# Softmax normalisation in the window attention moved from the vector engine to the scalar engine

A Trainium2 kernel in raw Bass, reviewed for correctness before it was run.

## The reference

~~~python
import jax, jax.numpy as jnp
from jax import lax
import numpy as np
D_MODEL = 1024
BATCH = 1
SEQ = 512
DEPTH = 2
CHUNK = 64
N_META = 16
HEAD_DIM = 64
N_Q_HEADS = D_MODEL // HEAD_DIM
N_KV_HEADS = N_Q_HEADS // 4
GROUP = N_Q_HEADS // N_KV_HEADS
WINDOW = 128
WINDOW_CHUNKS = WINDOW // CHUNK
CONV_CH = D_MODEL
CONV_K = 31
D_FF = ((8 * D_MODEL // 3 + 127) // 128) * 128
Q_W = N_Q_HEADS * HEAD_DIM
KV_W = N_KV_HEADS * HEAD_DIM
P_IN = 2 * CONV_CH + Q_W + 2 * KV_W + 2 * D_MODEL
EPS = 1e-6
NEG = -1e30
kernel_name = "hybrid_conformer_swa_sink_meta"
def rms_norm(x, g):
    xf = x.astype(jnp.float32)
    y = xf * lax.rsqrt(jnp.mean(xf * xf, axis=-1, keepdims=True) + EPS)
    return (y * g.astype(jnp.float32)).astype(x.dtype)
def layer_norm(x, g, b):
    xf = x.astype(jnp.float32)
    mu = jnp.mean(xf, axis=-1, keepdims=True)
    var = jnp.mean(jnp.square(xf - mu), axis=-1, keepdims=True)
    y = (xf - mu) * lax.rsqrt(var + EPS)
    return (y * g.astype(jnp.float32) + b.astype(jnp.float32)).astype(x.dtype)
def swiglu(h, w_in, w_out):
    gu = h @ w_in
    gate, up = gu[..., :D_FF], gu[..., D_FF:]
    return (jax.nn.silu(gate) * up) @ w_out
def conv_module(u_in, conv_w, conv_b, ln_g, ln_b, w_proj):
    a, b = u_in[..., :CONV_CH], u_in[..., CONV_CH:]
    u = a * jax.nn.sigmoid(b)
    u = lax.conv_general_dilated(
        u, conv_w[:, None, :], window_strides=(1,), padding=[(CONV_K - 1, 0)],
        dimension_numbers=("NWC", "WIO", "NWC"), feature_group_count=CONV_CH) + conv_b
    u = jax.nn.silu(layer_norm(u, ln_g, ln_b))
    return u @ w_proj
def _shift_chunks(t, s):
    if s == 0:
        return t
    return jnp.concatenate([jnp.zeros_like(t[:, :s]), t[:, :-s]], axis=1)
def _sink_softmax(s, sink):
    sink_b = jnp.broadcast_to(sink.astype(jnp.float32), s.shape[:-1] + (1,))
    p = jax.nn.softmax(jnp.concatenate([s, sink_b], axis=-1), axis=-1)
    return p[..., :-1]
def window_sink_attention(q, k, v, sinks):
    B, L = q.shape[0], q.shape[1]
    n_chunks = (L - N_META) // CHUNK
    scale = HEAD_DIM ** -0.5
    sink = sinks.reshape(N_KV_HEADS, GROUP)[..., None, None]
    km, vm = k[:, :N_META], v[:, :N_META]
    qr = q[:, N_META:].reshape(B, n_chunks, CHUNK, N_KV_HEADS, GROUP, HEAD_DIM)
    kr = k[:, N_META:].reshape(B, n_chunks, CHUNK, N_KV_HEADS, HEAD_DIM)
    vr = v[:, N_META:].reshape(B, n_chunks, CHUNK, N_KV_HEADS, HEAD_DIM)
    shifts = list(range(WINDOW_CHUNKS - 1, -1, -1))
    meta_b = lambda t: jnp.broadcast_to(t[:, None], (B, n_chunks) + t.shape[1:])
    keys = jnp.concatenate([meta_b(km)] + [_shift_chunks(kr, s) for s in shifts], axis=2)
    vals = jnp.concatenate([meta_b(vm)] + [_shift_chunks(vr, s) for s in shifts], axis=2)
    cidx = jnp.arange(n_chunks)
    valid = jnp.concatenate(
        [jnp.ones((n_chunks, N_META), bool)]
        + [jnp.broadcast_to((cidx >= s)[:, None], (n_chunks, CHUNK)) for s in shifts], axis=1)
    s_r = jnp.einsum("bnqhgd,bnkhd->bnhgqk", qr, keys,
                     preferred_element_type=jnp.float32) * scale
    s_r = jnp.where(valid[None, :, None, None, None, :], s_r, NEG)
    p_r = _sink_softmax(s_r, sink).astype(v.dtype)
    o_r = jnp.einsum("bnhgqk,bnkhd->bnqhgd", p_r, vals).reshape(B, n_chunks * CHUNK, Q_W)
    qm = q[:, :N_META].reshape(B, N_META, N_KV_HEADS, GROUP, HEAD_DIM)
    s_m = jnp.einsum("bqhgd,bkhd->bhgqk", qm, km, preferred_element_type=jnp.float32) * scale
    p_m = _sink_softmax(s_m, sink).astype(v.dtype)
    o_m = jnp.einsum("bhgqk,bkhd->bqhgd", p_m, vm).reshape(B, N_META, Q_W)
    return jnp.concatenate([o_m, o_r], axis=1)
def setup_inputs(seed: int = 0) -> dict:
    key = jax.random.key(seed)
    ks = jax.random.split(key, 24)
    nrm = lambda k, shape, s: jax.random.normal(k, shape, jnp.float32) * s
    gain = lambda k, shape: 1.0 + nrm(k, shape, 0.05)
    return {
        "x": nrm(ks[0], (BATCH, SEQ, D_MODEL), 1.0),
        "meta_tokens": nrm(ks[1], (N_META, D_MODEL), 1.0),
        "ffn1_norm": gain(ks[2], (DEPTH, D_MODEL)),
        "ffn1_w_in": nrm(ks[3], (DEPTH, D_MODEL, 2 * D_FF), D_MODEL ** -0.5),
        "ffn1_w_out": nrm(ks[4], (DEPTH, D_FF, D_MODEL), D_FF ** -0.5),
        "mix_norm": gain(ks[5], (DEPTH, D_MODEL)),
        "w_in": nrm(ks[6], (DEPTH, D_MODEL, P_IN), D_MODEL ** -0.5),
        "gate_bias": nrm(ks[7], (DEPTH, 2 * D_MODEL), 0.02),
        "conv_w": nrm(ks[8], (DEPTH, CONV_K, CONV_CH), CONV_K ** -0.5),
        "conv_b": nrm(ks[9], (DEPTH, CONV_CH), 0.02),
        "conv_ln_g": gain(ks[10], (DEPTH, CONV_CH)),
        "conv_ln_b": nrm(ks[11], (DEPTH, CONV_CH), 0.02),
        "conv_w_out": nrm(ks[12], (DEPTH, CONV_CH, D_MODEL), CONV_CH ** -0.5),
        "q_norm": gain(ks[13], (DEPTH, HEAD_DIM)),
        "k_norm": gain(ks[14], (DEPTH, HEAD_DIM)),
        "attn_sinks": nrm(ks[15], (DEPTH, N_Q_HEADS), 0.5),
        "attn_w_out": nrm(ks[16], (DEPTH, Q_W, D_MODEL), Q_W ** -0.5),
        "w_out": nrm(ks[17], (DEPTH, D_MODEL, D_MODEL), D_MODEL ** -0.5),
        "ffn2_norm": gain(ks[18], (DEPTH, D_MODEL)),
        "ffn2_w_in": nrm(ks[19], (DEPTH, D_MODEL, 2 * D_FF), D_MODEL ** -0.5),
        "ffn2_w_out": nrm(ks[20], (DEPTH, D_FF, D_MODEL), D_FF ** -0.5),
    }
def reference(x, meta_tokens, ffn1_norm, ffn1_w_in, ffn1_w_out, mix_norm, w_in, gate_bias,
              conv_w, conv_b, conv_ln_g, conv_ln_b, conv_w_out, q_norm, k_norm, attn_sinks,
              attn_w_out, w_out, ffn2_norm, ffn2_w_in, ffn2_w_out):
    B = x.shape[0]
    meta = jnp.broadcast_to(meta_tokens[None].astype(x.dtype), (B, N_META, D_MODEL))
    h_res = jnp.concatenate([meta, x], axis=1)
    L = h_res.shape[1]
    o_conv = 2 * CONV_CH
    o_q = o_conv + Q_W
    o_k = o_q + KV_W
    o_v = o_k + KV_W
    for i in range(DEPTH):
        h_res = h_res + 0.5 * swiglu(rms_norm(h_res, ffn1_norm[i]), ffn1_w_in[i], ffn1_w_out[i])
        h = rms_norm(h_res, mix_norm[i])
        proj = h @ w_in[i]
        y_a = conv_module(proj[..., :o_conv], conv_w[i], conv_b[i], conv_ln_g[i],
                          conv_ln_b[i], conv_w_out[i])
        q = rms_norm(proj[..., o_conv:o_q].reshape(B, L, N_Q_HEADS, HEAD_DIM), q_norm[i])
        k = rms_norm(proj[..., o_q:o_k].reshape(B, L, N_KV_HEADS, HEAD_DIM), k_norm[i])
        v = proj[..., o_k:o_v].reshape(B, L, N_KV_HEADS, HEAD_DIM)
        y_b = window_sink_attention(q, k, v, attn_sinks[i]) @ attn_w_out[i]
        gates = jax.nn.sigmoid(proj[..., o_v:] + gate_bias[i])
        merged = gates[..., :D_MODEL] * y_a + gates[..., D_MODEL:] * y_b
        h_res = h_res + merged @ w_out[i]
        h_res = h_res + 0.5 * swiglu(rms_norm(h_res, ffn2_norm[i]), ffn2_w_in[i], ffn2_w_out[i])
    return h_res[:, N_META:]
_drawn_inputs = setup_inputs
def setup_inputs(seed=0):
    import zlib
    import numpy as np
    out = dict(_drawn_inputs(seed))
    spreads = {}
    factors = {'gate_bias': 8.0,
     'conv_b': 3.191,
     'conv_ln_b': 6.589,
     'q_norm': 8.0,
     'k_norm': 8.0,
     'attn_sinks': 8.0}
    for name, (base, spread) in spreads.items():
        noise = np.random.default_rng([zlib.crc32(name.encode()), seed]).standard_normal(out[name].shape)
        drawn = base * np.exp(spread * noise) if base else spread * noise
        out[name] = __import__('jax').numpy.asarray(drawn.astype(out[name].dtype))
    for name, factor in factors.items():
        out[name] = (out[name] * factor).astype(out[name].dtype)
    return out
~~~

## The kernel before

This version passed the check below.

Parts that the change does not touch are left out, as marked.

~~~python
from contextlib import ExitStack
import concourse.bass as bass
from concourse import mybir
F32, F32R = mybir.dt.float32, mybir.dt.float32r
ACT = mybir.ActivationFunctionType
ALU = mybir.AluOpType
AX = mybir.AxisListType
P = 128
DEPTH, D, SEQ, META = 2, 1024, 512, 16
CHUNK, HD, CONV_K = 64, 64, 31
FF = 2816
NT = META + SEQ
NH = NT // 2
LAST = DEPTH - 1
KD, KF = D // P, FF // P
CHUNKS = ((0, 11), (11, KF))
CHUNK_T = 11
BLOCKS = ((0, 6), (6, CHUNK_T))
NB = KD * len(BLOCKS)
STAGES = 2 * DEPTH
KP = KD // 2
NQ, NKV = D // HD, D // HD // 4
GROUPS = NKV
NCH = SEQ // CHUNK
PAD = CHUNK - META
WIN = 2 * CHUNK
NEG = -1e30
EPS = 1e-6
O_B, O_Q = D, 2 * D
O_K = O_Q + NQ * HD
O_V = O_K + NKV * HD
O_GA = O_V + NKV * HD
O_GB = O_GA + D
R_FFN1, R_MIX, R_FFN2, R_CB, R_LG, R_LB, R_GA, R_GB, R_CW = range(9)
ROWS = R_CW + CONV_K
TB_GATE, TB_CONV = R_GA * DEPTH, R_CW * DEPTH
A, B, GA, GB = "a", "b", "ga", "gb"
FILL = [
# ... lines 39 to 43 left out
CONSTS = 5
GB_N = 11
TAPS = (9, 8, 7, 6, 7, 8, 3, 7, 4, 5, 8)
LATE = 9
U_SLOTS = 4
LN_SUMS = 2 * KD - 1
B_MIX = 0
B_ATT = B_MIX + GROUPS * GB_N
B_CONV, B_MO = B_ATT + KD, B_ATT + 2 * KD
NBLK = B_MO + KD
T_MIX, T_ATT, T_CONV, T_MO = B_MIX, B_ATT, B_CONV, B_MO
MIX_UNITS = (6, 4, 0, 2)
WHOLE = range(B_CONV, B_CONV + KD)
SLOT_TURNS = (NBLK - len(WHOLE)) // 4
OUT_UNITS = ((2, 4, 0), (10, 12, 8))
U_A, U_S12, U_S43, U_A22 = (0, 8), (2, 10), (4, 12), (6, 7)
BASE_UNITS, MORE_UNITS = 8, 6
B21, B22, T1, B11, T3, T2, T4 = range(7)
X7_PARTS = 3
PRODUCT = {"P1": (U_A, 0, B11), "P2": (U_A, 1, B21), "P3": (U_S43, 0, B22), "P4": (U_A22, 0, T4),
           "P5": (U_S12, 0, T1), "P6": (U_S12, 1, T2), "P7": (U_S43, 1, T3)}
NPOS = 1 + NCH
SB = 3
NBAT = NPOS // SB
WK = WIN + META
NS = 2 * SB * WK
PW = max(NS, 3 * NT // 2)
MB = 2 * META
MR = SB * MB
STRIP = 32
NSTRIP = P // STRIP
QW = 2 * P
def tap_order():
    order, active, left = [], [0], {j: 0 for j in range(KD)}
    nxt = 1
    while active:
        for j in list(active):
            order.append((j, left[j]))
            left[j] += 1
            if left[j] == CONV_K:
                active.remove(j)
        if nxt < KD and (len(order) >= TAPS[5] + TAPS[6] if nxt == 1 else len(active) < 2):
            active.append(nxt)
            nxt += 1
    return order
ORDER = tap_order()
STEP_OF = {tap: n + 1 for n, tap in enumerate(ORDER)}
def tok0(pos):
# ... lines 92 to 117 left out
REGION = regions()
# ... lines 119 to 142 left out
USED = {key: n + 3 for n, key in enumerate(tensor_order())}
# ... lines 144 to 183 left out
def build(nc, x, params, qk_gain, sinks, pairs, outs6, outs5, mixes, out):
    rows = lambda w: w.rearrange("l (k p) n -> p l k n", p=P)
    ctx = ExitStack()
    with ctx:
        def sb(name, shape, dt=F32, at=ctx):
            return at.enter_context(nc.sbuf_tensor(name, shape, dt))
        def sem(name):
            return ctx.enter_context(nc.semaphore(name))
# ... lines 192 to 249 left out
        po = ctx.enter_context(nc.psum_tensor("po", [P, 4, 512], F32))
        pstat = ctx.enter_context(nc.psum_tensor("pstat", [P, 2, 512], F32))
        ptr = ctx.enter_context(nc.psum_tensor("ptr", [P, 512], F32))
        pov = ctx.enter_context(nc.psum_tensor("pov", [P, 512], F32))
# ... lines 254 to 268 left out
        def slot(s, post=False):
            return bank(po[:, 2 * s:2 * s + 2, :], post)
        def cols(ap, post=False):
            if post:
                return ap[:, META:].rearrange("p (h n) -> p h n", h=1)
# ... lines 274 to 318 left out
        def x7_stage(s):
            return s
        def two(ap):
            return ap.rearrange("p (h n) -> p h n", h=2)
        def two1(ap):
            return ap.rearrange("p k (h n) -> p (k h) n", h=2)
        w_hi, w_neg = [sem(f"w_hi{s}") for s in range(4)], sem("w_neg")
# ... lines 326 to 345 left out
        x_hi, x_sq, x_lo = sem("x_hi"), sem("x_sq"), sem("x_lo")
        acc_done = sem("acc_done")
        stat_ready, std_ready, rms_ready = sem("stat_ready"), sem("std_ready"), sem("rms_ready")
        silu_done = sem("silu_done")
        h_hi, h_lo = sem("h_hi"), sem("h_lo")
        lay = sem("lay")
        qsq_ready, ksq_ready = sem("qsq_ready"), sem("ksq_ready")
        qk_stat, q_stat = sem("qk_stat"), sem("q_stat")
        qstd_ready, kstd_ready, v_ready = sem("qstd_ready"), sem("kstd_ready"), sem("v_ready")
        q_turned, halves_zero = sem("q_turned"), sem("halves_zero")
        qrms_ready, krms_ready, kn_ready = sem("qrms_ready"), sem("krms_ready"), sem("kn_ready")
        kn_dup = sem("kn_dup")
        tanh_done, u_ready = sem("tanh_done"), sem("u_ready")
        s_ready, mask_done, m_ready = sem("s_ready"), sem("mask_done"), sem("m_ready")
        max_step, neg_step = sem("max_step"), sem("neg_step")
        exp_done, p_ready = sem("exp_done"), sem("p_ready")
        tr_ready, pt_ready, pv_done = sem("tr_ready"), sem("pt_ready"), sem("pv_done")
        o_hi, o_lo = sem("o_hi"), sem("o_lo")
        conv_step = sem("conv_step")
        den_step, lay0 = sem("den_step"), sem("lay0")
        ln_acc, ln_mu, ln_d, ln_sq, ln_var = (sem(f"ln_{n}") for n in ("acc", "mu", "d", "sq", "var"))
        ln_std, ln_r, ln_y, ln_silu, ln_hi, ln_lo = (
            sem(f"ln_{n}") for n in ("std", "r", "y", "silu", "hi", "lo"))
        mg_sum, mg_hi, mg_lo = (sem(f"mg_{n}") for n in ("sum", "hi", "lo"))
        fin_out = sem("fin_out")
        block = ctx.enter_context(nc.Block())
        def tile(l, n):
            return l * NBLK + n
        def norm(l, which):
            return l * 3 + which
        def lead(l):
            return 1 if l == LAST else 0
        def batch(l, g, b):
            return (l * GROUPS + g) * NBAT + b
        def metas_from(l, b):
            return max(lead(l) - b * SB, 0)
        def o_from(l, b):
# ... lines 383 to 386 left out
        def _(sp):
# ... lines 388 to 444 left out
            for m in range(KD):
                sp.wait_ge(res_done, (STAGES * len(CHUNKS) - 1) * KD + m + 1)
                sp.dma_start(out[:, m, :], resid[:, m, META:]).then_inc(fin_out, 16)
            sp.wait_ge(fin_out, 16 * KD)
        @block.gpsimd
# ... lines 450 to 502 left out
        def _(act):
# ... lines 504 to 507 left out
            def neg(l, n):
# ... lines 509 to 511 left out
                if n in WHOLE:
                    act.wait_ge(cw_in[s], turn * 16)
                    func(mix_units(hi_units, n), mix_units(f32_units, n), ACT.Copy).then_inc(cw_hi, 1)
                    return
                act.wait_ge(w_hi[s], turn * 16)
                func(mix_units(lo_units, n), mix_units(hi_units, n).bitcast(F32), ACT.Copy, scale=-1.0)\
                    .then_inc(w_neg, 1)
            def base_hi(j):
# ... lines 520 to 522 left out
                hi = units(hi_units, U_A[REGION[j]], 2)
                func(hi, raw[:, j % 2, KP:3 * KP, :], ACT.Copy).then_inc(a_hi, 1)
                if j < 2:
                    return
                act.wait_ge(a_hi, j + 1)
                func(units(lo_units, U_A[REGION[j]], 2), hi.bitcast(F32), ACT.Copy, scale=-1.0).then_inc(a_neg, 1)
            def base22_hi(j):
                act.wait_ge(raw22_in[j % 2], 16 * (j // 2 + 1))
                if freed(j, "A22"):
                    act.wait_ge(blk_used, freed(j, "A22"))
                hi = units(hi_units, U_A22[REGION[j]], 1)
                func(hi, raw[:, j % 2, 0:KP, :], ACT.Copy).then_inc(a22_hi, 1)
                if j == 0:
                    return
# ... lines 537 to 543 left out
            def out_hi(s, c, m):
# ... lines 545 to 547 left out
                act.wait_ge(ob_in[m % 3], 16 * out_load(s, c, m))
                func(units(hi_units, u, 2)[:, 0:k, :], units(f32_units, u, 2)[:, 0:k, :], ACT.Copy).then_inc(ob_hi, 1)
            def copy_e1(j):
                act.wait_ge(blk_used, USED["P1", j])
                act.wait_ge(c12_taken, j)
                if j % KF == 0:
                    act.wait_ge(t_step, 4 * KP * (j // KF + 1) - 2)
                func(scratch(j)[4], x_bank(j), ACT.Copy).then_inc(e1_done, 1)
            def copy_e5(j):
                act.wait_ge(blk_used, USED["P5", j])
                act.wait_ge(c22_taken, j)
                func(scratch(j)[3], z_bank(j), ACT.Copy).then_inc(e5_done, 1)
            def copy_e6(j):
                act.wait_ge(blk_used, USED["P6", j])
                act.wait_ge(c11_taken, j + 1)
                func(scratch(j)[4], x_bank(j), ACT.Copy).then_inc(e6_done, 1)
            def silu(j):
                act.wait_ge(gate_done, 2 * j + 2)
                act.wait_ge(h_done, j)
                func(scratch(j)[1], scratch(j)[0], ACT.Silu).then_inc(silu_done, 1)
            def inner_hi(j):
                act.wait_ge(h_done, j + 1)
                a, w = of_pair(j)
                func(hh[:, chunk_of(j)[2], a:a + 2 * w], scratch(j)[2], ACT.Copy, scale=-1.0).then_inc(h_hi, 1)
            def x7_parts(l, which, s, m, gain):
                n = norm(l, which)
# ... lines 574 to 581 left out
                func(tmp[:, 3 * w:5 * w] if odd else tmp[:, 6 * w:8 * w], resid[:, m, a:], ACT.Identity,
                     scale=gain).then_inc(b_done, 1)
                if odd:
                    act.wait_ge(b_done, s * KD + m + 1)
                    n = 2 if s else 4
                    if s == 0:
                        act.wait_ge(t_step, 4 * k + 1)
                    func(x7h[:, kp, 0:n * w], tmp[:, 3 * w:(3 + n) * w], ACT.Copy).then_inc(x7_hi, n // 2)
                if s == 0 and m > 3:
                    act.wait_ge(sq_used, m - 3)
                func(sq_m[:, m % 2, a:] if s else first_sq(m), resid[:, m, a:], ACT.Square).then_inc(x_sq, 1)
                if odd:
                    act.wait_ge(t_step, 4 * k + 4)
                    func(x7h[:, kp, 4 * w:7 * w], tmp[:, 0:3 * w], ACT.Copy).then_inc(x7_hi, 1)
                elif s:
                    act.wait_ge(t_step, 4 * k + 1)
                    func(x7h[:, kp, 2 * w:4 * w], tmp[:, 5 * w:7 * w], ACT.Copy).then_inc(x7_hi, 1)
            def x_parts(l, which, m, s, gain):
                act.wait_ge(acc_done, (norm(l, which) - 1) * (KD + 2) + m + 1)
                xm = resid[:, m, :]
                func(xh[:, m, :], xm, ACT.Identity, scale=gain).then_inc(x_hi, 1)
                func(sq_m[:, s, :], xm, ACT.Square).then_inc(x_sq, 1)
            def gain_of(row, m):
# ... lines 605 to 698 left out
            act.wait_ge(const_done, CONSTS)
            func(negm[:, 0, 0:1], eps1[:, :], ACT.Copy).then_inc(pt_ready, 1)
            act.wait_ge(prm_in, 16)
            for m in range(KD):
# ... lines 703 to 709 left out
                    sum_hi(0, 0)
            sum_hi(0, 1)
            base_hi(1)
            def attn_exp(l, g, b, i):
                if b == 0 and i < lead(l):
                    return
                if i == (lead(l) if b == 0 else 0):
                    act.wait_ge(m_ready, (l * GROUPS + g) * NBAT + b + 1)
                for h in range(2):
                    scale, bias = qrms[:, b * SB + i, h:h + 1], negm[:, i, h:h + 1]
                    at = (2 * i + h) * WK
                    func(pw[:, (b + 1) % 2, at:at + WK], score(i, h),
                         ACT.Exp, scale=scale, bias=bias, accum_out=psum[:, i, h:h + 1])
                if i == SB - 1:
                    func(sexp[:, :, :], sdif[:, :, :], ACT.Exp).then_inc(exp_done, 1)
            def take_windows(l, g, b):
                act.wait_ge(tr_ready, 2 * batch(l, g, b) + 1)
                act.wait_ge(pv_done, batch(l, g, b) + 1)
                func(pt[:, 1:, :, :], ptr[:, :].rearrange("p (i h n) -> p i h n", i=2, h=2), ACT.Copy)\
                    .then_inc(pt_ready, 1)
            def take_metas(l, g, b):
                act.wait_ge(tr_ready, 2 * batch(l, g, b) + 2)
                if b:
                    func(pt[:, 0, :, :], ptr[:, 0:2 * P].rearrange("p (h n) -> p h n", h=2), ACT.Copy)
                n = MR - metas_from(l, b) * MB
                func(ptm[0:n, :], ptr[0:n, 2 * P:3 * P], ACT.Copy).then_inc(pt_ready, 1)
            def o_view(ap3, l, b):
                lo_, hi_ = o_from(l, b), tok0(b * SB + SB - 1) + CHUNK
                return ap3[:, :, lo_:hi_], pov[:, 0:384].rearrange("p (j n) -> p j n", j=2)[:, :, 0:hi_ - lo_]
            def take_o(l, g, b):
                act.wait_ge(pv_done, batch(l, g, b) + 2)
                dst, src = o_view(ah[:, 2 * g:2 * g + 2, :], l, b)
                func(dst, src, ACT.Copy).then_inc(o_hi, 1)
            def head_std(l, g):
                act.wait_ge(qk_stat, l * GROUPS + g + 1)
                func(two(t0[0:HD, :]), pstat[0:HD, :, 0:NH], ACT.Sqrt, bias=eps1[0:HD, :],
                     scale=1.0 / HD).then_inc(kstd_ready, 1)
                func(vw[:, :, :], ptr[:, :].rearrange("p (c d) -> p c d", d=HD), ACT.Copy)
                for i in range(SB):
                    a = i * MB
                    func(vz[a:a + META, i, 0, :], pov[a:a + META, 64:64 + HD], ACT.Copy)
                    ins = func(vz[a:a + MB, i, 1, :], pov[a:a + MB, 128:128 + HD], ACT.Copy)
                ins.then_inc(v_ready, 1)
            def query_std(l, g):
                act.wait_ge(q_stat, l * GROUPS + g + 1)
# ... lines 755 to 757 left out
            def fill_tanh(l, g, i):
# ... lines 759 to 762 left out
                if kind == B:
                    func(t1[:, :], t1[:, :], ACT.Tanh, scale=0.5).then_inc(tanh_done, 1)
                else:
                    buf, row = (ga, R_GA) if kind == GA else (gb, R_GB)
# ... lines 767 to 773 left out
            for l in range(DEPTH):
                ffn(l, 0)
                for g in range(GROUPS):
# ... lines 777 to 793 left out
                    act.wait_ge(out_taken, tile(l, T_MIX) + g * GB_N + 2 + 3)
                    func(t0[0:HD, 0:NH], kvp[0:HD, PAD:PAD + NH], ACT.Square)
                    func(t0[HD:P, 0:NH], kvp[0:HD, PAD + NH:], ACT.Square).then_inc(ksq_ready, 1)
                    h(3)
                    head_std(l, g)
                    fill_tanh(l, g, 3)
                    h(4)
                    query_std(l, g)
                    fill_tanh(l, g, 4)
                    h(5)
                    fill_tanh(l, g, 5)
                    for i in range(SB):
                        attn_exp(l, g, 0, i)
                    h(6)
                    fill_tanh(l, g, 6)
                    h(7)
                    take_windows(l, g, 0)
                    fill_tanh(l, g, 7)
                    for i in range(SB):
                        attn_exp(l, g, 1, i)
                    h(8)
                    take_metas(l, g, 0)
                    fill_tanh(l, g, 8)
                    take_o(l, g, 0)
                    attn_exp(l, g, 2, 0)
                    attn_exp(l, g, 2, 1)
                    take_windows(l, g, 1)
                    attn_exp(l, g, 2, 2)
                    h(9)
                    fill_tanh(l, g, 9)
                    take_metas(l, g, 1)
                    h(10)
                    take_o(l, g, 1)
                    fill_tanh(l, g, 10)
                g = GROUPS - 1
                take_windows(l, g, 2)
                take_metas(l, g, 2)
                take_o(l, g, 2)
                def block_hi(n):
                    neg(l, n + 1)
                block_hi(B_ATT + 2)
                block_hi(B_ATT + 3)
                post = l == LAST
                a = first(post)
                for k in range(KD):
                    act.wait_ge(ln_d, l * KD + k + 1)
                    act.wait_ge(ln_acc, l * LN_SUMS + KD - 1 + max(k - 1, 0))
                    func(sq_m[:, k % 2, a:], cv[:, k, a:], ACT.Square).then_inc(ln_sq, 1)
# ... lines 842 to 848 left out
                for k in range(KD):
# ... lines 850 to 852 left out
                    act.wait_ge(ln_silu, l * KD + k + 1)
                    func(xh[:, k, a:], cv[:, k, a:], ACT.Copy).then_inc(ln_hi, 1)
                    if k in (2, 6):
                        block_hi(B_ATT + (7 if k == 2 else 8))
                block_hi(B_ATT + 9)
                for m in range(KD):
                    block_hi(B_CONV + 2 + m)
                    act.wait_ge(mg_sum, l * KD + m + 1)
                    func(mh[:, m, a:], t1[:, a:], ACT.Copy).then_inc(mg_hi, 1)
                j0 = (2 * l + 1) * KF
                for m in range(KD):
# ... lines 864 to 878 left out
        def _(pe):
            mm, tr = nc.tensor.matmul, nc.tensor.transpose
            def products(l, n, out_slot, kt, mh_, ml_, begin=True, last=True, before=None, mid=None,
# ... lines 882 to 899 left out
                if done:
                    ins.then_inc(blk_used, 1)
            def seventh(name, j, bank, begin=True, ks=range(KP), before=None):
                part, at, operand = PRODUCT[name]
# ... lines 904 to 912 left out
                if KP - 1 in ks:
                    ins.then_inc(blk_used, 1)
            def free(l, t):
                pe.wait_ge(out_taken, tile(l, t) + 1)
            def stat(l, which):
                acc = acc_m
                pe.wait_ge(acc_done, norm(l, which) * (KD + 2))
                for h, t, width in pieces(drops(l, which)):
                    ins = mm(pstat[:, h, 0:width], ones[:, :], acc[:, t:t + width], start=True, stop=True)
                ins.then_inc(stat_ready, 1)
            def first_stat(m):
                pe.wait_ge(x_sq, m + 1)
                for h, t, width in pieces(False):
                    ins = mm(pstat[:, h, 0:width], ones[:, :], first_sq(m)[:, t:t + width], start=m == 0,
                             stop=m == KD - 1, skip_group_check=True)
                ins.then_inc(sq_used, 1)
            def x_tile(l, which):
                return lambda k: pe.wait_ge(x_lo, l * KD + k + 1)
# ... lines 931 to 939 left out
            def out_products(s, c, b, ks):
# ... lines 941 to 954 left out
                if size - 1 in ks:
                    ins.then_inc(blk_used, 1)
            def ffn(l, f):
                s, which = 2 * l + f, 2 * f
                for c, (ta, tb) in enumerate(CHUNKS):
# ... lines 960 to 966 left out
                    for j in range(j0, j1):
                        X, Y, Z = x_bank(j), y_bank(j), z_bank(j)
# ... lines 969 to 1038 left out
            def head_stats(l, g):
# ... lines 1040 to 1046 left out
                for c, t in ((64, PAD), (128, PAD + META - MB)):
                    for i in range(SB):
                        ins = mm(pov[i * MB:(i + 1) * MB, c:c + HD], kvp[HD:P, t:t + MB], ident[HD:P, HD:P], start=True,
                                 stop=True)
                ins.then_inc(qk_stat, 1)
            def query_stats(l, g):
                pe.wait_ge(qsq_ready, 2 * (l * GROUPS + g) + 2)
# ... lines 1054 to 1058 left out
                if not lead(l):
                    ins = mm(pov[0:STRIP, QW:QW + P], halves[:, :],
                             qsq[:, 0:CHUNK, :].rearrange("p n j -> p (n j)"), start=True, stop=True)
                ins.then_inc(q_stat, 1)
            def turn_queries(l, g):
                pe.wait_ge(qstd_ready, l * GROUPS + g + 1)
                if not lead(l):
                    tr(ptr[:, QW:QW + STRIP], qt[0:STRIP, QW:], ident[0:STRIP, 0:STRIP])
                for c in range(2):
                    ins = tr(ptr[:, c * P:(c + 1) * P], qt[:, c * P:(c + 1) * P], ident[:, :])
                ins.then_inc(q_turned, 1)
            def scores(l, g, b):
                n = (l * GROUPS + g) * NBAT + b
                if b == 0:
                    pe.wait_ge(kn_dup, 16 * (l * GROUPS + g + 1))
                else:
                    pe.wait_ge(exp_done, n)
                for i in range(lead(l) if b == 0 else 0, SB):
                    pos = b * SB + i
                    q = qb[:, tok0(pos):tok0(pos) + CHUNK, :].rearrange("p n j -> p (n j)")
                    rows_of = [slice(h * HD, (h + 1) * HD) for h in range(2)]
                    for h, r in enumerate(rows_of):
# ... lines 1081 to 1083 left out
                        else:
                            ins = mm(s_meta(i, h), q[r, :], kw[r, 0:META], start=True, stop=True)
                ins.then_inc(s_ready, 1)
            def turn_windows(l, g, b, positions):
                for n, i in enumerate(positions):
                    for h in range(2):
                        at = (2 * i + h) * WK + h * META
                        ins = tr(ptr[:, (2 * n + h) * P:(2 * n + h + 1) * P], pw[:, (b + 1) % 2, at:at + WIN],
                                 ident[:, :])
                return ins
            def turn_later(l, g, b):
                pe.wait_ge(p_ready, batch(l, g, b) + 1)
                pe.wait_ge(pt_ready, 2 * batch(l, g, b) + 1)
                turn_windows(l, g, b, (1, 2)).then_inc(tr_ready, 1)
            def turn_first(l, g, b):
                pe.wait_ge(pt_ready, 2 * batch(l, g, b) + 2)
                if b:
                    turn_windows(l, g, b, (0,))
                i0 = metas_from(l, b)
                tr(ptr[0:MR - i0 * MB, 2 * P:3 * P], pm[:, i0 * MB:], ident[:, :]).then_inc(tr_ready, 1)
            def mix_values(l, g, b):
                pe.wait_ge(pt_ready, 2 * batch(l, g, b) + 3)
                pe.wait_ge(o_lo, batch(l, g, b) + 1)
                i0 = metas_from(l, b)
                n = MR - i0 * MB
                for i in range(i0, SB):
                    pos = b * SB + i
                    w, off = npos(pos), tok0(pos) - o_from(l, b)
                    dst = pov[:, 0:384].rearrange("p (j n) -> p j n", j=2)[:, :, off:off + w]
                    cut = lambda a: a.rearrange("p (n j) -> p j n", j=2)[:, :, 0:w]
                    if pos:
                        for h in range(2):
                            mm(dst[h * HD:(h + 1) * HD], vw[:, pos - 1, :], cut(pt[:, i, h, :]), start=True,
                               stop=False, skip_group_check=True)
                    for h in range(2):
                        ins = mm(dst[h * HD:(h + 1) * HD], vz[0:n, i - i0, h, :], cut(ptm[0:n, :]), start=pos == 0,
                                 stop=True, skip_group_check=True)
                ins.then_inc(pv_done, 1)
            def mixer_in(l):
                for g in range(GROUPS):
                    L = lambda b, gg=g: turn_later(l, gg, b)
                    F = lambda b, gg=g: turn_first(l, gg, b)
                    V = lambda b, gg=g: mix_values(l, gg, b)
                    S = lambda b, gg=g: scores(l, gg, b)
# ... lines 1128 to 1158 left out
            for l in range(DEPTH):
# ... lines 1160 to 1163 left out
                def ln_sum(count, done):
                    pe.wait_ge(ln_acc, l * LN_SUMS + count)
                    for h, t, width in pieces(post):
                        ins = mm(pstat[:, h, 0:width], ones[:, :], acc_m[:, t:t + width],
                                 start=True, stop=True)
                    ins.then_inc(done, 1)
                ln_sum(KD - 1, ln_mu)
                for m in range(2, KD):
# ... lines 1172 to 1184 left out
        def _(dve):
            tt, ts, stt = nc.vector.tensor_tensor, nc.vector.tensor_scalar, nc.vector.scalar_tensor_tensor
            flat = lambda ap: ap.rearrange("p k n -> p (k n)")
            def at(ap, m, t=0):
                return flat(ap[:, bass.ds(m, 1), t:])
            nc.vector.memset(halves[:, :], 0.0).then_inc(halves_zero, 1)
# ... lines 1191 to 1205 left out
            def x7_operands(l, which, s, m):
# ... lines 1207 to 1225 left out
                dve.wait_ge(t_step, 4 * k + 1)
                stt(t2, t1, -1.0, b22, ALU.mult, ALU.subtract).then_inc(t_step, 1)
                dve.wait_ge(t_step, 4 * k + 3)
                stt(t4, t2, -1.0, b21, ALU.mult, ALU.subtract).then_inc(t_step, 1)
                low(2, B21, 3, 2 if s else 4)
                if s:
# ... lines 1232 to 1349 left out
            def inner(j):
# ... lines 1351 to 1353 left out
                dve.wait_ge(silu_done, j + 1)
                tt(h[:, 0:w], x_bank(j), silu[:, 0:w], ALU.mult).then_inc(c21_taken, 1)
                dve.wait_ge(c22_taken, j + 1)
                tt(h[:, w:], h[:, w:], silu[:, w:], ALU.mult).then_inc(h_done, 1)
            def inner_lo(j):
                a, w = of_pair(j)
# ... lines 1360 to 1459 left out
            def taps(l, begin, last):
                a = first(l == LAST)
                for j, k in ORDER[begin:last]:
                    u = ub[:, j % U_SLOTS, k + a:k + NT]
                    w = lp[:, j, R_CW + k:R_CW + k + 1]
                    if k == 0:
                        dve.wait_ge(u_ready, l * KD + j + 1)
                        ts(cv[:, j, a:], u, w, lp[:, j, R_CB:R_CB + 1], ALU.mult, ALU.add).then_inc(conv_step, 1)
                    else:
                        dve.wait_ge(conv_step, l * KD * CONV_K + STEP_OF[j, k - 1])
                        stt(cv[:, j, a:], u, w, cv[:, j, a:], ALU.mult, ALU.add).then_inc(conv_step, 1)
            def take(l, g, i):
                n = g * GB_N + i
# ... lines 1473 to 1477 left out
                else:
                    kind, j = FILL[g][i - 3]
                    if kind == A:
                        if j >= U_SLOTS:
                            dve.wait_ge(conv_step, l * KD * CONV_K + STEP_OF[j - U_SLOTS, CONV_K - 1])
                        stt(two(ub[:, j % U_SLOTS, CONV_K - 1:]), slot(ps(n)), 0.5, two(rms[:, :]),
                            ALU.mult, ALU.mult).then_inc(out_taken, 1)
                        return
                    dst = t1[:, :] if kind == B else (ga if kind == GA else gb)[:, j, :]
                post = short(l, g, i)
                tt(cols(dst, post), slot(ps(n), post), cols(rms[:, :], post), ALU.mult).then_inc(out_taken, 1)
            def glu(l, g, i):
                if i < 3 or FILL[g][i - 3][0] != B:
# ... lines 1491 to 1493 left out
                u = ub[:, j % U_SLOTS, CONV_K - 1:]
                stt(u, t1[:, :], 1.0, u, ALU.add, ALU.mult).then_inc(u_ready, 1)
                return 1
            windows = kw[0:HD, META:].rearrange("p (c n) -> p c n", n=WK)
# ... lines 1498 to 1507 left out
                chunks = lambda a, n: a[:, META:META + n * CHUNK].rearrange("p (c n) -> p c n", n=CHUNK)
                n1 = NCH - 1
                stt(windows[:, 1:, 0:CHUNK], chunks(k, n1), lgkq[:, :], chunks(r, n1), ALU.mult, ALU.mult)
                stt(windows[:, :, CHUNK:WIN], chunks(k, NCH), lgkq[:, :], chunks(r, NCH), ALU.mult, ALU.mult)\
                    .then_inc(kn_ready, 1)
            def query_rms(l, g):
                n = l * GROUPS + g
                dve.wait_ge(q_turned, n + 1)
                if not lead(l):
                    nc.vector.reciprocal(qrms[:, 0, :], ptr[:, QW:QW + 2])
                nc.vector.reciprocal(qrms[:, 1:, :].rearrange("p (r c) h -> p r c h", c=2),
                                     ptr[:, 0:QW].rearrange("p (c r x) -> p r c x", c=2, x=STRIP)[:, :, :, 0:2])\
                    .then_inc(qrms_ready, 1)
                dve.wait_ge(qrms_ready, n + 1)
                ts(nqrms[:, :, :], qrms[:, :, :], -1.0, None, ALU.mult)
            MAX_STEPS, DEN_STEPS = 2, 2
            def row_max(l, g, b):
                n = (l * GROUPS + g) * NBAT + b
                dve.wait_ge(s_ready, n + 1)
                if b == 0:
                    for h in range(2):
                        if not lead(l):
                            nc.vector.memset(s_win(0, h), NEG)
                        nc.vector.memset(s_win(1, h)[:, 0:CHUNK], NEG).then_inc(mask_done, 1)
                    dve.wait_ge(mask_done, 2 * (l * GROUPS + g + 1))
                nc.vector.tensor_reduce(smax[:, :, :].rearrange("p i h -> p h i"), scr, AX.X,
                                        ALU.max).then_inc(max_step, 1)
                dve.wait_ge(max_step, n * MAX_STEPS + 1)
                tt(negm[:, :, :], smax[:, :, :], nqrms[:, b * SB:(b + 1) * SB, :], ALU.mult)\
                    .then_inc(max_step, 1)
                dve.wait_ge(max_step, n * MAX_STEPS + 2)
                ns = lsink[:, g:g + 1, :].to_broadcast([P, SB, 2])
                tt(negm[:, :, :], negm[:, :, :], ns, ALU.min).then_inc(neg_step, 1)
                dve.wait_ge(neg_step, n + 1)
                tt(sdif[:, :, :], negm[:, :, :], ns, ALU.subtract).then_inc(m_ready, 1)
            def norm_p(l, g, b):
                n = (l * GROUPS + g) * NBAT + b
                dve.wait_ge(exp_done, n + 1)
                tt(rden[:, :, :], psum[:, :, :], sexp[:, :, :], ALU.add).then_inc(den_step, 1)
                dve.wait_ge(den_step, DEN_STEPS * n + 1)
                nc.vector.reciprocal(rden[:, :, :], rden[:, :, :]).then_inc(den_step, 1)
                dve.wait_ge(den_step, DEN_STEPS * n + 2)
                i0 = metas_from(l, b)
                w = pw[:, (b + 1) % 2, 0:NS].rearrange("p (i k) -> p i k", k=2 * WK)
                rd = rden[:, :, :].rearrange("p i (h o) -> p i h o", o=1)[:, i0:, :, :]
                dve.wait_ge(tr_ready, 2 * batch(l, g, b))
                tt(pm[:, :].rearrange("p (i h k) -> p i h k", i=SB, h=2)[:, i0:, :, :],
                   w[:, i0:, WIN:WIN + MB].rearrange("p i (h k) -> p i h k", h=2),
                   rd.to_broadcast([P, SB - i0, 2, META]), ALU.mult)
                i1 = 0 if b else 1
                win = bass.AP(tensor=w.tensor, offset=w[:, i1:, :].offset,
                              ap=[w.ap[0], [2 * WK, SB - i1], [WK + META, 2], [1, WIN]])
                rd = rden[:, :, :].rearrange("p i (h o) -> p i h o", o=1)[:, i1:, :, :]
                tt(win, win, rd.to_broadcast([P, SB - i1, 2, WIN]), ALU.mult).then_inc(p_ready, 1)
            def o_lo_part(l, g, b):
                dve.wait_ge(o_hi, (l * GROUPS + g) * NBAT + b + 1)
                a, z = o_from(l, b), tok0(b * SB + SB - 1) + CHUNK
                src = pov[:, 0:384].rearrange("p (j n) -> p j n", j=2)[:, :, 0:z - a]
                js = slice(2 * g, 2 * g + 2)
                tt(al[:, js, a:z], src, ah[:, js, a:z].bitcast(F32), ALU.subtract).then_inc(o_lo, 1)
            for l in range(DEPTH):
                ffn(l, 0)
                nc.vector.memset(ub[:, :, 0:CONV_K - 1], 0.0)
                nc.vector.memset(kvp[:, 0:PAD], 0.0)
                nc.vector.memset(kw[0:HD, META:META + CHUNK], 0.0)
                nc.vector.memset(vz[:, :, :, :], 0.0)
                rms_of(l, 1)
                dve.wait_ge(rms_ready, rms_turns(2 * l + 1))
                tap, inputs = 0, 0
                for g in range(GROUPS):
                    for i in range(GB_N):
                        if i == 9:
                            o_lo_part(l, g, 0)
                        take(l, g, i)
                        if i == 1 and g:
                            o_lo_part(l, g - 1, 2)
                        if i == 3:
                            head_rms(l, g)
                        if i == 5:
                            query_rms(l, g)
                            row_max(l, g, 0)
                        if i == 6:
                            norm_p(l, g, 0)
                        if i == 8:
                            norm_p(l, g, 1)
                            row_max(l, g, 2)
                        if i == 10:
                            o_lo_part(l, g, 1)
                        n = tap
                        while n < min(tap + TAPS[i], len(ORDER)) and ORDER[n][0] < inputs:
                            n += 1
                        taps(l, tap, n)
                        tap = n
                        inputs += glu(l, g, i)
                        if i == 6:
                            row_max(l, g, 1)
                        if i == 9:
                            norm_p(l, g, 2)
                post = l == LAST
                a = first(post)
                def whole_lo(m):
                    if m >= KD:
                        return
                    n = B_CONV + m
                    dve.wait_ge(cw_hi, l * KD + m + 1)
                    tt(mix_units(lo_units, n), mix_units(f32_units, n), mix_units(hi_units, n).bitcast(F32),
                       ALU.subtract).then_inc(cw_lo, 1)
                def take_att(m):
                    ready(l, B_ATT + m)
                    stt(cols(gb[:, m, :], post), cols(gb[:, m, :], post), 1.0, slot(ps(m), post), ALU.add, ALU.mult)\
                        .then_inc(out_taken, 1)
                late = len(ORDER) - tap
                taps(l, tap, tap + min(late, LATE))
# ... lines 1621 to 1653 left out
                for k in range(KD + 1):
                    if k < KD:
                        tt(cv[:, k, a:], cv[:, k, a:], rms[:, a:], ALU.mult).then_inc(ln_y, 1)
                    if k:
                        dve.wait_ge(ln_hi, l * KD + k)
# ... lines 1659 to 1681 left out
def laid_out(inputs):
# ... lines 1683 to 1703 left out
    return {
# ... lines 1705 to 1707 left out
        "sinks": np.ascontiguousarray(np.tile(heads, (HD, 1, 1, 1))),
# ... lines 1709 to 1713 left out
def kernel(**inputs):
# ... lines 1715 to 1719 left out
    for name, a in laid_out(inputs).items():
        arrays[f"in_{name}"] = a
        args.append(nc.dram_tensor(f"in_{name}", a.shape, mybir.dt.from_np(a.dtype), kind="ExternalInput").ap())
    out = nc.dram_tensor("out_0", (P, KD, SEQ), F32, kind="ExternalOutput").ap()
# ... lines 1724 to 1727 left out
~~~

## The change

The change takes the multiplication of attention probabilities by the reciprocal denominators off the vector engine, which is also busy with the convolution taps. The vector engine keeps only the small sum and reciprocal in `sums`. The scalar engine scales each score segment in place with a per-partition `scale` operand and releases window positions 1 and 2 first, so that the tensor engine can start turning them. It then scales position 0 and gathers the meta columns into `pm`, announced by a new semaphore `pm_ready`.

~~~diff
--- before.py
+++ after.py
@@ -72,8 +72,9 @@
 MR = SB * MB
 STRIP = 32
 NSTRIP = P // STRIP
 QW = 2 * P
+DEN_STEPS = 2
 def tap_order():
     order, active, left = [], [0], {j: 0 for j in range(KD)}
     nxt = 1
     while active:
@@ -357,9 +358,9 @@
         kn_dup = sem("kn_dup")
         tanh_done, u_ready = sem("tanh_done"), sem("u_ready")
         s_ready, mask_done, m_ready = sem("s_ready"), sem("mask_done"), sem("m_ready")
         max_step, neg_step = sem("max_step"), sem("neg_step")
-        exp_done, p_ready = sem("exp_done"), sem("p_ready")
+        exp_done, p_ready, pm_ready = sem("exp_done"), sem("p_ready"), sem("pm_ready")
         tr_ready, pt_ready, pv_done = sem("tr_ready"), sem("pt_ready"), sem("pv_done")
         o_hi, o_lo = sem("o_hi"), sem("o_lo")
         conv_step = sem("conv_step")
         den_step, lay0 = sem("den_step"), sem("lay0")
@@ -721,8 +722,26 @@
                     func(pw[:, (b + 1) % 2, at:at + WK], score(i, h),
                          ACT.Exp, scale=scale, bias=bias, accum_out=psum[:, i, h:h + 1])
                 if i == SB - 1:
                     func(sexp[:, :, :], sdif[:, :, :], ACT.Exp).then_inc(exp_done, 1)
+            def norm_p(l, g, b):
+                n = batch(l, g, b)
+                i0 = metas_from(l, b)
+                act.wait_ge(den_step, DEN_STEPS * (n + 1))
+                act.wait_ge(tr_ready, 2 * n)
+                def segments(positions):
+                    for i in positions:
+                        for h in range(2):
+                            seg = pw[:, (b + 1) % 2, (2 * i + h) * WK:(2 * i + h + 1) * WK]
+                            ins = func(seg, seg, ACT.Copy, scale=rden[:, i, h:h + 1])
+                    return ins
+                segments((1, 2)).then_inc(p_ready, 1)
+                if not i0:
+                    segments((0,))
+                act.wait_ge(p_ready, n + 1)
+                w = pw[:, (b + 1) % 2, 0:NS].rearrange("p (i k) -> p i k", k=2 * WK)
+                func(pm[:, i0 * MB:].rearrange("p (i k) -> p i k", k=MB), w[:, i0:, WIN:WIN + MB], ACT.Copy)\
+                    .then_inc(pm_ready, 1)
             def take_windows(l, g, b):
                 act.wait_ge(tr_ready, 2 * batch(l, g, b) + 1)
                 act.wait_ge(pv_done, batch(l, g, b) + 1)
                 func(pt[:, 1:, :, :], ptr[:, :].rearrange("p (i h n) -> p i h n", i=2, h=2), ACT.Copy)\
@@ -805,16 +824,18 @@
                     for i in range(SB):
                         attn_exp(l, g, 0, i)
                     h(6)
                     fill_tanh(l, g, 6)
+                    norm_p(l, g, 0)
                     h(7)
                     take_windows(l, g, 0)
                     fill_tanh(l, g, 7)
                     for i in range(SB):
                         attn_exp(l, g, 1, i)
                     h(8)
                     take_metas(l, g, 0)
                     fill_tanh(l, g, 8)
+                    norm_p(l, g, 1)
                     take_o(l, g, 0)
                     attn_exp(l, g, 2, 0)
                     attn_exp(l, g, 2, 1)
                     take_windows(l, g, 1)
@@ -822,8 +843,9 @@
                     h(9)
                     fill_tanh(l, g, 9)
                     take_metas(l, g, 1)
                     h(10)
+                    norm_p(l, g, 2)
                     take_o(l, g, 1)
                     fill_tanh(l, g, 10)
                 g = GROUPS - 1
                 take_windows(l, g, 2)
@@ -1096,8 +1118,9 @@
                 pe.wait_ge(pt_ready, 2 * batch(l, g, b) + 1)
                 turn_windows(l, g, b, (1, 2)).then_inc(tr_ready, 1)
             def turn_first(l, g, b):
                 pe.wait_ge(pt_ready, 2 * batch(l, g, b) + 2)
+                pe.wait_ge(pm_ready, batch(l, g, b) + 1)
                 if b:
                     turn_windows(l, g, b, (0,))
                 i0 = metas_from(l, b)
                 tr(ptr[0:MR - i0 * MB, 2 * P:3 * P], pm[:, i0 * MB:], ident[:, :]).then_inc(tr_ready, 1)
@@ -1519,9 +1542,9 @@
                                      ptr[:, 0:QW].rearrange("p (c r x) -> p r c x", c=2, x=STRIP)[:, :, :, 0:2])\
                     .then_inc(qrms_ready, 1)
                 dve.wait_ge(qrms_ready, n + 1)
                 ts(nqrms[:, :, :], qrms[:, :, :], -1.0, None, ALU.mult)
-            MAX_STEPS, DEN_STEPS = 2, 2
+            MAX_STEPS = 2
             def row_max(l, g, b):
                 n = (l * GROUPS + g) * NBAT + b
                 dve.wait_ge(s_ready, n + 1)
                 if b == 0:
@@ -1539,27 +1562,16 @@
                 ns = lsink[:, g:g + 1, :].to_broadcast([P, SB, 2])
                 tt(negm[:, :, :], negm[:, :, :], ns, ALU.min).then_inc(neg_step, 1)
                 dve.wait_ge(neg_step, n + 1)
                 tt(sdif[:, :, :], negm[:, :, :], ns, ALU.subtract).then_inc(m_ready, 1)
-            def norm_p(l, g, b):
+            def sums(l, g, b):
                 n = (l * GROUPS + g) * NBAT + b
                 dve.wait_ge(exp_done, n + 1)
+                if n:
+                    dve.wait_ge(pm_ready, n)
                 tt(rden[:, :, :], psum[:, :, :], sexp[:, :, :], ALU.add).then_inc(den_step, 1)
                 dve.wait_ge(den_step, DEN_STEPS * n + 1)
                 nc.vector.reciprocal(rden[:, :, :], rden[:, :, :]).then_inc(den_step, 1)
-                dve.wait_ge(den_step, DEN_STEPS * n + 2)
-                i0 = metas_from(l, b)
-                w = pw[:, (b + 1) % 2, 0:NS].rearrange("p (i k) -> p i k", k=2 * WK)
-                rd = rden[:, :, :].rearrange("p i (h o) -> p i h o", o=1)[:, i0:, :, :]
-                dve.wait_ge(tr_ready, 2 * batch(l, g, b))
-                tt(pm[:, :].rearrange("p (i h k) -> p i h k", i=SB, h=2)[:, i0:, :, :],
-                   w[:, i0:, WIN:WIN + MB].rearrange("p i (h k) -> p i h k", h=2),
-                   rd.to_broadcast([P, SB - i0, 2, META]), ALU.mult)
-                i1 = 0 if b else 1
-                win = bass.AP(tensor=w.tensor, offset=w[:, i1:, :].offset,
-                              ap=[w.ap[0], [2 * WK, SB - i1], [WK + META, 2], [1, WIN]])
-                rd = rden[:, :, :].rearrange("p i (h o) -> p i h o", o=1)[:, i1:, :, :]
-                tt(win, win, rd.to_broadcast([P, SB - i1, 2, WIN]), ALU.mult).then_inc(p_ready, 1)
             def o_lo_part(l, g, b):
                 dve.wait_ge(o_hi, (l * GROUPS + g) * NBAT + b + 1)
                 a, z = o_from(l, b), tok0(b * SB + SB - 1) + CHUNK
                 src = pov[:, 0:384].rearrange("p (j n) -> p j n", j=2)[:, :, 0:z - a]
@@ -1586,11 +1598,11 @@
                         if i == 5:
                             query_rms(l, g)
                             row_max(l, g, 0)
                         if i == 6:
-                            norm_p(l, g, 0)
+                            sums(l, g, 0)
                         if i == 8:
-                            norm_p(l, g, 1)
+                            sums(l, g, 1)
                             row_max(l, g, 2)
                         if i == 10:
                             o_lo_part(l, g, 1)
                         n = tap
@@ -1601,9 +1613,9 @@
                         inputs += glu(l, g, i)
                         if i == 6:
                             row_max(l, g, 1)
                         if i == 9:
-                            norm_p(l, g, 2)
+                            sums(l, g, 2)
                 post = l == LAST
                 a = first(post)
                 def whole_lo(m):
                     if m >= KD:
~~~

## The check

The check is the build for the chip, then a run in the instruction-level simulator with its race detector on. The run must end, and the outputs must be finite and agree with the reference within bounds. The ways it can end:

A. it passes
B. a data race: two accesses to the same memory (SBUF, PSUM or DRAM) that nothing orders, a PSUM bank conflict among them
C. a semaphore race: a wait that different increments can meet, or an increment or clear that is not ordered with a wait and can change what the wait sees
D. deadlock or hang: instructions wait on each other for ever, whether the build finds the cycle, the simulator stops, or the run times out
E. NaN or inf turns up in an output or on the way
F. wrong values: finite, but they differ from the reference by more than the check allows
G. a read of memory that was never written or still holds another tile's data, or an access out of bounds
H. the build refuses the kernel: no space, an operand or instruction that the hardware rules do not allow, or a check of the builder such as low-precision accumulation
I. the chip stops the program with an error

## The review, before the run

**Same-engine order inside the new `norm_p` (least trusted).** The scalar engine issues, in order:
- four in-place scalings for positions 1 and 2, the last with `.then_inc(p_ready, 1)`;
- `if not i0: segments((0,))`, two more in-place scalings with no increment;
- `act.wait_ge(p_ready, n + 1)`;
- the copy of `w[:, i0:, WIN:WIN + MB]` into `pm`.

Take l=0, g=0, b=0, so n=0 and i0=0. Segment (0,0) writes columns 0..143 of `pw` slot 1, and (0,1) writes 144..287. The `pm` copy reads columns 128..159 for position 0, which overlaps both.

The wait needs `p_ready` ≥ 1. Segment (2,1) supplies that, and it was issued before both position-0 scalings. In-order completion lets a wait cover instructions older than its producer, never younger ones. So nothing orders the two writes before the read.

The rest of the kernel does not rely on program order for such a case. `base_hi` waits on its own `a_hi` before reading `hi`, and `x7_parts` waits on `b_done` before reading `tmp`. `taps` waits on `conv_step` even when another tap usually stands between. The Trainium skill's page "VectorE: DVE Perf Modes" also says that same-engine read-after-write is unsafe without a semaphore, and reports stale reads.

`metas_from` gives i0=0 in all 12 batches of layer 0 and 8 of the 12 in layer 1. Only b=0 of the last layer avoids the problem. A stale read would put unnormalised exponentials into `pm`.

**`rden`.** The vector engine writes it and the scalar engine reads it after `act.wait_ge(den_step, DEN_STEPS * (n + 1))`, that is 2 per batch. Reuse is guarded by `dve.wait_ge(pm_ready, n)`, whose producer follows every scaling of batch n-1. Safe.

**`psum`, `sexp`, `sdif`.** `sums(b)` stays ahead of the next `row_max` on the vector engine, and `m_ready` gates the next exponentials. Safe.

**`pm` reuse.** `act.wait_ge(tr_ready, 2 * n)` covers both turns of every earlier batch. `turn_first` waits for `pm_ready` ≥ n+1, which also covers position 0 of `pw` when b>0. Safe.

**`pw` across engines.** `turn_later` reads only positions 1 and 2, whose last scaling carries `p_ready`. The concurrent scalings of position 0 touch other columns. `attn_exp(l, g, 2, ...)` reuses slot 1 only after `take_metas(l, g, 0)`. Safe.

**Deadlock.**
- `norm_p(0)` needs `sums(0)`, which follows only take 6 and the exponentials already issued.
- `norm_p(1)` needs `sums(1)` and the first turn of batch 0. That turn needs `take_windows(0)` and `pm_ready` 1, both earlier on the scalar engine.
- `norm_p(2)` needs `sums(2)` and `tr_ready` 2n for its own batch; `take_metas(1)` has already waited for that value.
- `sums(n)` waits for `norm_p(n-1)`, which never needs `sums(n)`.

No cycle found, though the tensor engine's interleaving is not fully shown.

**Semaphore counts.** `p_ready` and `pm_ready` each gain one per batch, and the waits use n+1 or n. Moving `DEN_STEPS` to module level is consistent.

**Shapes and layout.** `pm[:, i0 * MB:]` becomes [P, SB-i0, 32], matching the source. h=0 metas sit at 128..143 and h=1 metas at 144..159, so the gather is right.

**Uninitialised reads.** When l is last and b=0, position 0 is skipped exactly where `attn_exp` skips it.

**Numerics.** Position 0 of batch 0 now also scales its masked window, which holds zeros. The fp32 scaling is equivalent. `ACT.Copy` with a per-partition scale is new in the code shown, which used `Identity` for that, so a small build risk remains.

Chances: A 8%, B 83%, C 1%, D 2%, E 0.5%, F 2%, G 0.5%, H 2.5%, I 0.5%.

Forecast: B

## The result

The version failed with a data race.

~~~text
RaceCondition: Single-core race (core 0)
READ(pw) without proper synchronization with prior op WRITE(pw) which is Activation instruction #355, but this READ is only synchronized with Activation instructions through #354.
Prior Instruction I-2469 : ACT Activation out=[dt.float32@pw_set+864:[[1728, 128], [1, 144]]] in=[dt.float32@pw_set+864:[[1728, 128], [1, 144]], 0, dt.float32@rden_set:[[6, 128], [1, 1]], 0] func=ActivationFunctionType.Copy 
Current Instruction I-2472 : ACT Activation wait:S[p_ready]>=1 out=[dt.float32@pm_set:[[96, 128], [1, 96]]] in=[dt.float32@pw_set+992:[[1728, 128], [288, 3], [1, 32]], 0, 1, 0] func=ActivationFunctionType.Copy  update:S[pm_ready]++1
~~~

## The repair

A later version passed the same check. Against the failing version:

~~~diff
--- before.py
+++ after.py
@@ -354,18 +354,19 @@
         qk_stat, q_stat = sem("qk_stat"), sem("q_stat")
         qstd_ready, kstd_ready, v_ready = sem("qstd_ready"), sem("kstd_ready"), sem("v_ready")
         q_turned, halves_zero = sem("q_turned"), sem("halves_zero")
         qrms_ready, krms_ready, kn_ready = sem("qrms_ready"), sem("krms_ready"), sem("kn_ready")
         kn_dup = sem("kn_dup")
         tanh_done, u_ready = sem("tanh_done"), sem("u_ready")
         s_ready, mask_done, m_ready = sem("s_ready"), sem("mask_done"), sem("m_ready")
         max_step, neg_step = sem("max_step"), sem("neg_step")
         exp_done, p_ready, pm_ready = sem("exp_done"), sem("p_ready"), sem("pm_ready")
+        norm_first = sem("norm_first")
         tr_ready, pt_ready, pv_done = sem("tr_ready"), sem("pt_ready"), sem("pv_done")
         o_hi, o_lo = sem("o_hi"), sem("o_lo")
         conv_step = sem("conv_step")
         den_step, lay0 = sem("den_step"), sem("lay0")
         ln_acc, ln_mu, ln_d, ln_sq, ln_var = (sem(f"ln_{n}") for n in ("acc", "mu", "d", "sq", "var"))
         ln_std, ln_r, ln_y, ln_silu, ln_hi, ln_lo = (
             sem(f"ln_{n}") for n in ("std", "r", "y", "silu", "hi", "lo"))
         mg_sum, mg_hi, mg_lo = (sem(f"mg_{n}") for n in ("sum", "hi", "lo"))
         fin_out = sem("fin_out")
@@ -730,20 +731,21 @@
                 act.wait_ge(tr_ready, 2 * n)
                 def segments(positions):
                     for i in positions:
                         for h in range(2):
                             seg = pw[:, (b + 1) % 2, (2 * i + h) * WK:(2 * i + h + 1) * WK]
                             ins = func(seg, seg, ACT.Copy, scale=rden[:, i, h:h + 1])
                     return ins
                 segments((1, 2)).then_inc(p_ready, 1)
                 if not i0:
-                    segments((0,))
+                    segments((0,)).then_inc(norm_first, 1)
                 act.wait_ge(p_ready, n + 1)
+                act.wait_ge(norm_first, n + 1 - lead(l) * (g + 1))
                 w = pw[:, (b + 1) % 2, 0:NS].rearrange("p (i k) -> p i k", k=2 * WK)
                 func(pm[:, i0 * MB:].rearrange("p (i k) -> p i k", k=MB), w[:, i0:, WIN:WIN + MB], ACT.Copy)\
                     .then_inc(pm_ready, 1)
             def take_windows(l, g, b):
                 act.wait_ge(tr_ready, 2 * batch(l, g, b) + 1)
                 act.wait_ge(pv_done, batch(l, g, b) + 1)
                 func(pt[:, 1:, :, :], ptr[:, :].rearrange("p (i h n) -> p i h n", i=2, h=2), ACT.Copy)\
                     .then_inc(pt_ready, 1)
             def take_metas(l, g, b):
~~~

## Which parts matter

Each of these was run through the same check:

- only the part of the repair at lines 363 to 363 (from `tr_ready, pt_ready, pv_done = sem("tr_ready"), sem("pt_ready"), sem("p`) of the failing version: failed with a data race, as before

## Why

The fault is in the new scalar-engine `norm_p`. It issues its work in this order:

1. `segments((1, 2)).then_inc(p_ready, 1)`: four in-place scalings, with the increment on the last, position 2, h=1.
2. `segments((0,))`: two more in-place scalings, for position 0, with no increment.
3. `act.wait_ge(p_ready, n + 1)`, then the copy of `w[:, i0:, WIN:WIN + MB]` into `pm`.

The wait is meant to order the copy after the scalings it reads. Its only producer was issued before step 2. It therefore covers positions 1 and 2 and says nothing about position 0.

The tool's message can be matched to this by arithmetic. `WK` is 144, and `NS` and `PW` are both 864, so one partition's row of `pw` is 1728 columns and slot 1 starts at 864. The prior instruction writes `pw_set+864` for 144 columns, scaled by `rden` at offset 0. That is position 0, h=0, in slot 1.

The current instruction reads from `pw_set+992`, which is 864 + `WIN`, as three runs of 32 at step 288. Three runs mean i0 = 0, and `S[p_ready]>=1` means n = 0, so this is layer 0, group 0, batch 0.

The write covers 864 to 1007 and the first run of the read covers 992 to 1023. They share 992 to 1007, the h=0 meta columns. The second scaling of position 0 covers 1008 to 1151 and so overlaps the read at 1008 to 1023; the message names only the h=0 write.

The message says the read is synchronised only "through #354" while the write is #355. In issue order, the instruction just before the position 0, h=0 scaling is the one that carries `p_ready`. The numbers fit that order.

The repair adds `norm_first`, puts `.then_inc(norm_first, 1)` on the last scaling of position 0, and makes the copy wait for `n + 1 - lead(l) * (g + 1)`. That producer is issued after the h=0 scaling, so one wait covers both.

The count is exact. Layer 0 makes one increment per batch, 12 in all. In layer 1, batch 0 of each group skips position 0:
- At g=0, b=0, n=12 the wait asks for 12, which layer 0 has supplied.
- At b=1, n=13 it asks for 13.
- At g=1, b=0, n=15 it asks for 14, which is 12 plus the two increments of group 0.

This is a cure, because the copy now really follows the writes it reads. The `p_ready` wait still matters where i0 is 1, because `norm_first` then covers nothing of that batch.

The declaration alone failed with the same race, as it adds no ordering. The increment and the wait were not run separately. By the code, the wait without the increment would never be met at n=0, and the increment without a wait would order nothing.

## On a chip

Harm on a chip is possible but not shown: a stale read would put unnormalised exponentials into `pm` and give wrong attention output with no error. The Trainium skill's page "VectorE: DVE Perf Modes" reports stale same-engine reads without a semaphore, including a ScalarE accumulator output used as the next op's `scale`, but also that one intervening op removes the effect on the vector engine. Here the second scaling of position 0 lies between the reported write and the copy, while that second scaling, which the copy also reads, has no engine instruction between itself and the copy. The evidence does not settle whether either pair would misread.

## The review in hindsight

The review was right in letter, place and batch. The deciding step was to ask which instruction supplies the awaited value: "Segment (2,1) supplies that, and it was issued before both position-0 scalings." It had also compared columns and found the overlap at 128 to 159 of the slot, which is 992 to 1023 in the message.

It also found which batches escape, by working out `metas_from` for both layers. The repair's threshold makes the same exception for batch 0 of the last layer.

One leftover doubt is now closed. The review kept a small build risk for `ACT.Copy` with a per-partition scale. The simulator's message shows such an instruction with `rden` as operand, and the repaired version, which keeps it, passed.

## What to carry to other kernels

When a block of work is split so that its first part can be announced early, check every later wait on that early semaphore. Of that engine's own compute, it covers at most the instruction that carries the increment and those issued before it; it covers nothing issued after on that engine, and DMAs do not complete in issue order. Compare the consumer's columns with those of every instruction between the increment and the wait; a same-engine reader needs this too. If the part that was split off is conditional, the awaited count must account for the trips that skip it.
